# Reordering of small TensorE matmuls in the RWKV chunk recurrence, output and gate stages, and of issue-order hints around the second norm and the w_up stream

A Trainium2 kernel in Tile, reviewed for correctness before it was run.

## The reference

~~~python
import math
import numpy as np
import jax
import jax.numpy as jnp
from jax import lax
D_MODEL = 2048
BATCH = 1
SEQ = 256
DEPTH = 1
RWKV_HEAD_DIM = 64
RWKV_WIDTH = D_MODEL // 2
RWKV_HEADS = RWKV_WIDTH // RWKV_HEAD_DIM
DECAY_LORA = 64
ICLR_LORA = 64
GATE_LORA = 160
RWKV_GN_EPS = 64e-5
NSA_HEAD_DIM = 64
NSA_WIDTH = D_MODEL // 2
NSA_HEADS = NSA_WIDTH // NSA_HEAD_DIM
NSA_KV_HEADS = 4
NSA_GROUP = NSA_HEADS // NSA_KV_HEADS
NSA_KV_WIDTH = NSA_KV_HEADS * NSA_HEAD_DIM
CMP_BLOCK = 32
CMP_STRIDE = 16
SEL_BLOCK = 64
N_SEL = 8
WINDOW = 512
QUERY_BLOCK = 128
REL_BUCKETS = 32
REL_MAX_DIST = 128
D_FF = 4 * D_MODEL
NORM_EPS = 1e-6
NEG_INF = -1e30
FORCE_SCORE = 1e4
RWKV_COLS = 3 * RWKV_WIDTH + DECAY_LORA + ICLR_LORA + GATE_LORA
NSA_COLS = NSA_WIDTH + 6 * NSA_KV_WIDTH + 3 * NSA_HEADS
MERGE_COLS = 2 * D_MODEL
IN_COLS = RWKV_COLS + NSA_COLS + MERGE_COLS
kernel_name = 'rwkv7_nsa_hybrid_block'
def rms_norm(x, g, eps=NORM_EPS):
    xf = x.astype(jnp.float32)
    y = xf * lax.rsqrt(jnp.mean(xf * xf, axis=-1, keepdims=True) + eps)
    return (y * g.astype(jnp.float32)).astype(x.dtype)
def token_shift(p):
    return jnp.pad(p, ((0, 0), (1, 0), (0, 0)))[:, :-1]
def rel_bucket(rel):
    n = jnp.maximum(rel, 0)
    max_exact = REL_BUCKETS // 2
    nf = jnp.maximum(n, max_exact).astype(jnp.float32)
    large = max_exact + (jnp.log(nf / max_exact) / math.log(REL_MAX_DIST / max_exact)
                         * (REL_BUCKETS - max_exact)).astype(jnp.int32)
    large = jnp.minimum(large, REL_BUCKETS - 1)
    return jnp.where(n < max_exact, n, large)
def masked_softmax(s, mask):
    s = jnp.where(mask, s.astype(jnp.float32), NEG_INF)
    p = jax.nn.softmax(s, axis=-1)
    return jnp.where(mask, p, 0.0)
def cmp_to_sel_matrix(T):
    nc = T // CMP_STRIDE - CMP_BLOCK // CMP_STRIDE + 1
    ns = T // SEL_BLOCK
    cs = np.arange(nc) * CMP_STRIDE
    ss = np.arange(ns) * SEL_BLOCK
    lo = np.maximum(cs[:, None], ss[None, :])
    hi = np.minimum(cs[:, None] + CMP_BLOCK, ss[None, :] + SEL_BLOCK)
    return (np.maximum(hi - lo, 0) / CMP_BLOCK).astype(np.float32)
def compress(x, pe, w1, w2):
    B, T, G, hd = x.shape
    n_sub = CMP_BLOCK // CMP_STRIDE
    nc = T // CMP_STRIDE - n_sub + 1
    sub = x.reshape(B, T // CMP_STRIDE, CMP_STRIDE, G, hd)
    blocks = jnp.concatenate([sub[:, j:j + nc] for j in range(n_sub)], axis=2)
    blocks = blocks + pe[:, None, :]
    flat = jnp.moveaxis(blocks, 3, 2).reshape(B, nc, G, CMP_BLOCK * hd)
    return jax.nn.gelu(flat @ w1) @ w2
def rwkv7_mix(p, mu, w0, w2, a0, a2, g2, k_k, k_a, r_k, ln_w, ln_b):
    B, T, _ = p.shape
    H, N, C = RWKV_HEADS, RWKV_HEAD_DIM, RWKV_WIDTH
    p = (p + (token_shift(p) - p) * mu).astype(jnp.float32)
    cuts = np.cumsum([C, C, C, DECAY_LORA, ICLR_LORA]).tolist()
    r, k, v, xw, xa, xg = jnp.split(p, cuts, axis=-1)
    w = -jax.nn.softplus(-(w0 + jnp.tanh(xw) @ w2)) - 0.5
    a = jax.nn.sigmoid(a0 + xa @ a2)
    g = jax.nn.sigmoid(xg) @ g2
    heads = lambda z: z.reshape(B, T, H, N)
    kk = heads(k * k_k)
    kk = kk / jnp.maximum(jnp.sqrt(jnp.sum(kk * kk, axis=-1, keepdims=True)), 1e-12)
    k = heads(k * (1.0 + (a - 1.0) * k_a))
    r, v, a = heads(r), heads(v), heads(a)
    decay = jnp.exp(-jnp.exp(heads(w)))
    seq = tuple(jnp.moveaxis(z, 1, 0) for z in (r, decay, k, v, -kk, kk * a))
    def step(S, inp):
        r_t, w_t, k_t, v_t, a_t, b_t = inp
        sa = jnp.einsum('bhij,bhj->bhi', S, a_t)
        S = S * w_t[:, :, None, :] + sa[..., None] * b_t[:, :, None, :] + v_t[..., None] * k_t[:, :, None, :]
        return S, jnp.einsum('bhij,bhj->bhi', S, r_t)
    S0 = jnp.zeros((B, H, N, N), jnp.float32)
    _, y = lax.scan(step, S0, seq)
    y = jnp.moveaxis(y, 0, 1)
    mean = jnp.mean(y, axis=-1, keepdims=True)
    var = jnp.mean(jnp.square(y - mean), axis=-1, keepdims=True)
    y = ((y - mean) * lax.rsqrt(var + RWKV_GN_EPS)).reshape(B, T, C) * ln_w + ln_b
    bonus = (jnp.sum(r * k * r_k, axis=-1, keepdims=True) * v).reshape(B, T, C)
    return (y + bonus) * g
def nsa_mix(p, pe_k, w1_k, w2_k, pe_v, w1_v, w2_v, q_g, k_g, rel_bias):
    B, T, _ = p.shape
    G, Hg, hd = NSA_KV_HEADS, NSA_GROUP, NSA_HEAD_DIM
    QB = QUERY_BLOCK
    q = p[..., :NSA_WIDTH].reshape(B, T, G, Hg, hd)
    kv = p[..., NSA_WIDTH:NSA_WIDTH + 6 * NSA_KV_WIDTH].reshape(B, T, 6, G, hd)
    gates = jax.nn.sigmoid(p[..., NSA_WIDTH + 6 * NSA_KV_WIDTH:]).reshape(B, T, G, Hg, 3)
    q = rms_norm(q, q_g) * (hd ** -0.5)
    ns = T // SEL_BLOCK
    kc = rms_norm(compress(kv[:, :, 0], pe_k, w1_k, w2_k), k_g[0])
    vc = compress(kv[:, :, 1], pe_v, w1_v, w2_v)
    nc = kc.shape[1]
    ks = rms_norm(kv[:, :, 2], k_g[1]).reshape(B, ns, SEL_BLOCK, G, hd).transpose(0, 3, 1, 2, 4)
    vs = kv[:, :, 3].reshape(B, ns, SEL_BLOCK, G, hd).transpose(0, 3, 1, 2, 4)
    pad = ((0, 0), (WINDOW, 0), (0, 0), (0, 0))
    kw = jnp.pad(rms_norm(kv[:, :, 4], k_g[2]), pad)
    vw = jnp.pad(kv[:, :, 5], pad)
    table = rel_bias.reshape(REL_BUCKETS, G, Hg)
    table_g = jnp.transpose(table, (1, 0, 2))
    cmp_end = jnp.arange(nc) * CMP_STRIDE + CMP_BLOCK - 1
    sel_m = jnp.asarray(cmp_to_sel_matrix(T))
    k_sel = min(N_SEL, ns)
    b_ix = jnp.arange(B)[:, None, None, None]
    g_ix = jnp.arange(G)[None, :, None, None]
    blk = jnp.arange(ns)
    def query_block(i):
        t0 = i * QB
        t = t0 + jnp.arange(QB)
        qb = lax.dynamic_slice_in_dim(q, t0, QB, axis=1)
        gb = lax.dynamic_slice_in_dim(gates, t0, QB, axis=1)
        rel_c = t[:, None] - cmp_end[None, :]
        bias_c = jnp.transpose(table[rel_bucket(rel_c)], (2, 3, 0, 1))
        s_c = jnp.einsum('btghd,bngd->bghtn', qb, kc) + bias_c
        p_c = masked_softmax(s_c, rel_c >= 0)
        o_c = jnp.einsum('bghtn,bngd->btghd', p_c.astype(vc.dtype), vc)
        imp = jnp.einsum('bghtn,nj->bgtj', p_c, sel_m)
        cur = t[:, None] // SEL_BLOCK
        allowed = blk[None, :] <= cur
        forced = (blk[None, :] == 0) | (blk[None, :] == cur) | (blk[None, :] == cur - 1)
        score = jnp.where(forced, FORCE_SCORE, jnp.where(allowed, imp, -1.0))
        _, idx = lax.top_k(score, k_sel)
        kg = ks[b_ix, g_ix, idx]
        vg = vs[b_ix, g_ix, idx]
        pos = idx[..., None] * SEL_BLOCK + jnp.arange(SEL_BLOCK)
        rel_s = t[None, None, :, None, None] - pos
        bias_s = jnp.moveaxis(table_g[g_ix[..., None], rel_bucket(rel_s)], -1, 2)
        s_s = jnp.einsum('btghd,bgtksd->bghtks', qb, kg) + bias_s
        mask_s = (rel_s >= 0)[:, :, None].reshape(B, G, 1, QB, k_sel * SEL_BLOCK)
        p_s = masked_softmax(s_s.reshape(B, G, Hg, QB, k_sel * SEL_BLOCK), mask_s)
        p_s = p_s.reshape(B, G, Hg, QB, k_sel, SEL_BLOCK).astype(vg.dtype)
        o_s = jnp.einsum('bghtks,bgtksd->btghd', p_s, vg)
        kwb = lax.dynamic_slice_in_dim(kw, t0, QB + WINDOW, axis=1)
        vwb = lax.dynamic_slice_in_dim(vw, t0, QB + WINDOW, axis=1)
        kpos = t0 - WINDOW + jnp.arange(QB + WINDOW)
        rel_w = t[:, None] - kpos[None, :]
        mask_w = (rel_w >= 0) & (rel_w < WINDOW) & (kpos[None, :] >= 0)
        bias_w = jnp.transpose(table[rel_bucket(rel_w)], (2, 3, 0, 1))
        s_w = jnp.einsum('btghd,bsgd->bghts', qb, kwb) + bias_w
        p_w = masked_softmax(s_w, mask_w).astype(vwb.dtype)
        o_w = jnp.einsum('bghts,bsgd->btghd', p_w, vwb)
        return gb[..., 0:1] * o_c + gb[..., 1:2] * o_s + gb[..., 2:3] * o_w
    outs = lax.map(query_block, jnp.arange(T // QB))
    return jnp.moveaxis(outs, 0, 1).reshape(B, T, NSA_WIDTH)
def setup_inputs(seed: int = 0) -> dict:
    key = jax.random.key(seed)
    keys = iter(jax.random.split(key, 40))
    nrm = lambda shape, scale: scale * jax.random.normal(next(keys), shape, jnp.float32)
    L, D, hd = DEPTH, D_MODEL, NSA_HEAD_DIM
    return {
        'x': nrm((BATCH, SEQ, D), 1.0),
        'c': nrm((BATCH, D), 1.0),
        'w_ada': nrm((L, D, 6 * D), 0.5 * D ** -0.5),
        'b_ada': nrm((L, 6 * D), 0.01),
        'norm1_g': 1.0 + nrm((L, D), 0.02),
        'norm2_g': 1.0 + nrm((L, D), 0.02),
        'w_in': nrm((L, D, IN_COLS), D ** -0.5),
        'rwkv_mu': jax.random.uniform(next(keys), (L, RWKV_COLS), jnp.float32),
        'rwkv_w0': jax.random.uniform(next(keys), (L, RWKV_WIDTH), jnp.float32, -6.0, -1.0),
        'rwkv_w2': nrm((L, DECAY_LORA, RWKV_WIDTH), 0.1 * DECAY_LORA ** -0.5),
        'rwkv_a0': nrm((L, RWKV_WIDTH), 0.1),
        'rwkv_a2': nrm((L, ICLR_LORA, RWKV_WIDTH), 0.1 * ICLR_LORA ** -0.5),
        'rwkv_g2': nrm((L, GATE_LORA, RWKV_WIDTH), GATE_LORA ** -0.5),
        'rwkv_k_k': 0.85 + nrm((L, RWKV_WIDTH), 0.05),
        'rwkv_k_a': 1.0 + nrm((L, RWKV_WIDTH), 0.05),
        'rwkv_r_k': nrm((L, RWKV_HEADS, RWKV_HEAD_DIM), 0.1),
        'rwkv_ln_w': 1.0 + nrm((L, RWKV_WIDTH), 0.02),
        'rwkv_ln_b': nrm((L, RWKV_WIDTH), 0.01),
        'cmp_pe_k': nrm((L, CMP_BLOCK, hd), 0.02),
        'cmp_w1_k': nrm((L, CMP_BLOCK * hd, hd), (CMP_BLOCK * hd) ** -0.5),
        'cmp_w2_k': nrm((L, hd, hd), hd ** -0.5),
        'cmp_pe_v': nrm((L, CMP_BLOCK, hd), 0.02),
        'cmp_w1_v': nrm((L, CMP_BLOCK * hd, hd), (CMP_BLOCK * hd) ** -0.5),
        'cmp_w2_v': nrm((L, hd, hd), hd ** -0.5),
        'q_norm_g': 1.0 + nrm((L, hd), 0.02),
        'k_norm_g': 1.0 + nrm((L, 3, hd), 0.02),
        'rel_bias': nrm((REL_BUCKETS, NSA_HEADS), 0.5),
        'w_o_rwkv': nrm((L, RWKV_WIDTH, D), RWKV_WIDTH ** -0.5),
        'w_o_nsa': nrm((L, NSA_WIDTH, D), NSA_WIDTH ** -0.5),
        'w_out': nrm((L, D, D), D ** -0.5),
        'w_up': nrm((L, D, D_FF), D ** -0.5),
        'w_down': nrm((L, D_FF, D), D_FF ** -0.5),
    }
def reference(x, c, w_ada, b_ada, norm1_g, norm2_g, w_in, rwkv_mu, rwkv_w0, rwkv_w2, rwkv_a0, rwkv_a2,
              rwkv_g2, rwkv_k_k, rwkv_k_a, rwkv_r_k, rwkv_ln_w, rwkv_ln_b, cmp_pe_k, cmp_w1_k, cmp_w2_k,
              cmp_pe_v, cmp_w1_v, cmp_w2_v, q_norm_g, k_norm_g, rel_bias, w_o_rwkv, w_o_nsa, w_out,
              w_up, w_down):
    D = D_MODEL
    for l in range(DEPTH):
        mod = jnp.einsum('bd,de->be', jax.nn.silu(c), w_ada[l]) + b_ada[l]
        sh1, sc1, gt1, sh2, sc2, gt2 = jnp.split(mod[:, None, :], 6, axis=-1)
        h = rms_norm(x, norm1_g[l]) * (1.0 + sc1) + sh1
        proj = jnp.einsum('btd,dc->btc', h, w_in[l])
        p_rwkv = proj[..., :RWKV_COLS]
        p_nsa = proj[..., RWKV_COLS:RWKV_COLS + NSA_COLS]
        merge_g = jax.nn.sigmoid(proj[..., RWKV_COLS + NSA_COLS:])
        o_a = rwkv7_mix(p_rwkv, rwkv_mu[l], rwkv_w0[l], rwkv_w2[l], rwkv_a0[l], rwkv_a2[l], rwkv_g2[l],
                        rwkv_k_k[l], rwkv_k_a[l], rwkv_r_k[l], rwkv_ln_w[l], rwkv_ln_b[l]).astype(x.dtype)
        o_b = nsa_mix(p_nsa, cmp_pe_k[l], cmp_w1_k[l], cmp_w2_k[l], cmp_pe_v[l], cmp_w1_v[l], cmp_w2_v[l],
                      q_norm_g[l], k_norm_g[l], rel_bias)
        y_a = o_a @ w_o_rwkv[l]
        y_b = o_b @ w_o_nsa[l]
        mixed = merge_g[..., :D] * y_a + merge_g[..., D:] * y_b
        x = x + gt1 * (mixed @ w_out[l])
        h = rms_norm(x, norm2_g[l]) * (1.0 + sc2) + sh2
        x = x + gt2 * (jnp.square(jax.nn.relu(h @ w_up[l])) @ w_down[l])
    return x
_first_inputs = setup_inputs
def setup_inputs(seed=0):
    import zlib
    import numpy as np
    out = dict(_first_inputs(seed))
    spreads = {}
    factors = {'b_ada': 3.578,
     'norm1_g': 8.0,
     'norm2_g': 48.304,
     'rwkv_w2': 64.0,
     'rwkv_a0': 8.0,
     'rwkv_a2': 8.0,
     'rwkv_k_k': 64.0,
     'rwkv_k_a': 7.761,
     'rwkv_ln_w': 64.0,
     'rwkv_ln_b': 64.0,
     'cmp_pe_k': 64.0,
     'cmp_w1_k': 29.776,
     'cmp_w2_k': 30.464,
     'cmp_pe_v': 64.0,
     'q_norm_g': 64.0,
     'k_norm_g': 64.0,
     'rel_bias': 30.488,
     'rwkv_w0': 8.0,
     'cmp_w1_v': 8.0,
     'cmp_w2_v': 8.0,
     'w_o_nsa': 4.774}
    for name, (base, spread) in spreads.items():
        noise = np.random.default_rng([zlib.crc32(name.encode()), seed]).standard_normal(out[name].shape)
        drawn = base * np.exp(spread * noise) if base else spread * noise
        out[name] = jnp.asarray(drawn.astype(out[name].dtype))
    for name, factor in factors.items():
        out[name] = (out[name] * factor).astype(out[name].dtype)
    return out
_drawn_inputs = setup_inputs
def setup_inputs(seed=0):
    import zlib
    import numpy as np
    out = dict(_drawn_inputs(seed))
    spreads = {}
    factors = {'rwkv_w0': 6.142, 'rwkv_w2': 8.0, 'rwkv_k_k': 8.0, 'rwkv_ln_w': 8.0, 'rwkv_ln_b': 8.0}
    for name, (base, spread) in spreads.items():
        noise = np.random.default_rng([zlib.crc32(name.encode()), seed]).standard_normal(out[name].shape)
        drawn = base * np.exp(spread * noise) if base else spread * noise
        out[name] = jnp.asarray(drawn.astype(out[name].dtype))
    for name, factor in factors.items():
        out[name] = (out[name] * factor).astype(out[name].dtype)
    return out
~~~

## The kernel before

This version passed the check below.

Parts that the change does not touch are left out, as marked.

~~~python
import contextlib
import math
from contextlib import ExitStack
import numpy as np
import concourse.bass as bass
import concourse.tile as tile
from concourse import mybir
from concourse._compat import with_exitstack
FT = mybir.dt.float32
FR = mybir.dt.float32r
AF = mybir.ActivationFunctionType
OP = mybir.AluOpType
AX = mybir.AxisListType
T = 256
D = 2048
KC = 16
FF = 8192
NEG = -1e30
C1 = -0.5 * math.exp(-0.5)
P_BADA, P_N1, P_N2, P_MU, P_A0, P_KK, P_KA, P_RK, P_LNW, P_LNB = 0, 96, 112, 128, 155, 163, 171, 179, 187, 195
P_QG, P_KG0, P_KG1, P_KG2, P_PEK, P_PEV, NPRM = 203, 204, 205, 206, 207, 223, 239
C_ID, C_MSK, C_HS, C_ONE, C_BLK, C_CUM, C_SEL, NCST = 0, 128, 192, 224, 225, 353, 609, 737
@with_exitstack
def block_kernel(ctx, tc, a):
# ... lines 25 to 33 left out
    def pool(name, bufs, space=None):
        kw = {"space": space} if space else {}
        return ctx.enter_context(tc.tile_pool(name=name, bufs=bufs, **kw))
# ... lines 37 to 46 left out
    pmm = pool("pmm", 4, bass.MemoryType.PSUM)
    px = pool("px", 4, bass.MemoryType.PSUM)
    dr = pool("dr", 1, bass.MemoryType.DRAM)
    def B16(name, shape, dt=FT):
        return b16.tile(shape, dt, name=name, tag="b16")
    def B8(name, shape, dt=FT):
        return b8.tile(shape, dt, name=name, tag="b8")
    def RAW(name, shape):
        return rawp.tile(shape, FT, name=name, tag="raw")
    def T2(name, shape, dt=FT):
        return t2.tile(shape, dt, name=name, tag="t2")
    def ST(name, shape, dt=FT):
        return stp.tile(shape, dt, name=name, tag="st")
    def PX(name, shape=(128, 512)):
        return px.tile(list(shape), FT, name=name, tag="px")
    def PM(name, shape=(128, 512)):
        return pmm.tile(list(shape), FT, name=name, tag="pm")
    V, S, PE = nc.vector, nc.scalar, nc.tensor
    def act(out, in_, func, **kw):
        return S.activation(out, in_, func, **kw).ins
    def tt(out, x, y, op):
        return V.tensor_tensor(out, x, y, op=op).ins
    def stt(out, x, s, y, op0, op1):
        return V.scalar_tensor_tensor(out, x, s, y, op0=op0, op1=op1).ins
    def ts(out, x, s1, s2, op0, op1):
        V.tensor_scalar(out, x, s1, s2, op0=op0, op1=op1)
    def mm(out, l, r, start=True, stop=True):
        PE.matmul(out, l, r, start=start, stop=stop, skip_group_check=True)
    def mm3(out, lh, ll, rh, rl, start, stop):
        mm(out, lh, rh, start, False)
        mm(out, lh, rl, False, False)
        mm(out, ll, rh, False, stop)
    STREAM = 0
    MAIN = 1 << 20
    START = -(1 << 20)
    tc.cur_priority = START
    sb = sbp.tile([128, D], FT, name="sb", tag="sb")
    crow = B8("crow", [1, D])
    nc.sync.dma_start(crow, a["c"])
    one1 = cst.tile([1, 128], FT, name="one1")
    V.memset(one1, 1.0)
    xn = B16("xn", [128, KC, T])
    xT = a["xT"].rearrange("(k p) t -> p k t", p=128)
    for i in range(4):
        nc.sync.dma_start(xn[:, 4 * i:4 * i + 4], xT[:, 4 * i:4 * i + 4])
    cs = cst.tile([128, C_BLK], FT, name="cs")
    nc.scalar.dma_start(cs, a["consts"][:, 0:C_BLK])
    prm = cst.tile([128, NPRM], FT, name="prm")
    nc.scalar.dma_start(prm, a["params"])
    ident = cs[:, C_ID:C_ID + 128]
    one = cs[:, C_ONE:C_ONE + 1]
    ones = one.to_broadcast([128, 128])
    msk = cs[:, C_MSK:C_MSK + 64]
    eps = cst.tile([128, 3], FT, name="eps")
    for i, e in enumerate((0.0, 1e-6, 64e-5)):
        V.memset(eps[:, i:i + 1], e)
    modc = cst.tile([128, 96], FT, name="modc")
    am = cst.tile([128, 32], FT, name="am")
    pd = cst.tile([128, 64], FT, name="pd")
# ... lines 106 to 111 left out
    for i in range(4):
# ... lines 113 to 116 left out
        stt(o, o, 1.0, ps, OP.add, OP.mult)
    hold = []
    def behind():
        i = hold.pop() if hold else None
        return tc.issue_after(i) if i else contextlib.nullcontext()
    def ada_dot(r, s, start, out):
        with behind():
            V.tensor_tensor_reduce(out=r, in0=r, in1=s, scale=0.5, scalar=start,
                                    op0=OP.mult, op1=OP.add, accum_out=out)
    apb = [B16("ap0", [128, 2, D]), B16("ap1", [128, 2, D])]
    apn = [0]
    SLOTS = 2
# ... lines 129 to 134 left out
    def ada(e):
        part = sm.tile([128, 1], FT, name="adap", tag="sm1")
# ... lines 137 to 146 left out
    def split(raw, hi, lo):
        i = ahold.pop() if ahold else None
        with tc.issue_after(i) if i else contextlib.nullcontext():
            S.copy(hi, raw)
        with behind():
            tt(lo, raw, hi.bitcast(FT), OP.subtract)
    csr = cst.tile([128, NCST - C_BLK], FR, name="csr")
    cst2 = T2("cst2", [128, NCST - C_BLK])
    nc.scalar.dma_start(cst2, a["consts"][:, C_BLK:NCST])
    S.copy(csr, cst2)
    blk, cum, sel = csr[:, 0:128], csr[:, 128:384], csr[:, 384:512]
    def head_sums(ps, jp, x):
# ... lines 159 to 168 left out
    def weights(segs, W):
        with prio(STREAM):
            r = RAW("wr", [128, 2, W])
            for src, c0, w in segs:
                lastw[0] = nc.sync.dma_start(r[:, :, c0:c0 + w], src.rearrange("(k p) c -> p k c", p=128)).ins
            hi = whip.tile([128, 2, W], FR, name="whi", tag="whi")
            lo = wlop.tile([128, 2, W], FR, name="wlo", tag="wlo")
            split(r, hi, lo)
        return hi, lo
    starting = [True]
    later = []
    pace = [0, 0]
    def next_ada(f=ada):
        pace[1] += pace[0]
        while later and pace[1] >= 1:
            pace[1] -= 1
            with prio(STREAM):
                f(later.pop(0))
    def proj(segs_of, W, ms, rhi, rlo, kps, evac, banks=None, first=True, last=True):
        nb = (len(ms) + 1) // 2
        ps = banks or [PM("pp") for _ in range(nb)]
        for i, kp in enumerate(kps):
            hi, lo = weights(segs_of(kp), W)
            next_ada(ada_long if starting[0] else ada)
            todo = [[(k, m) for m in range(len(ms))] for k in range(2)]
            if 0 and i == len(kps) - 1 and nb == 2:
                todo = [[(k, m) for k in range(2) for m in range(len(ms)) if m // 2 == b] for b in range(2)]
            for part in todo:
                for k, m in part:
                    (c0, cw), kc = ms[m], 2 * kp + k
                    o = ps[m // 2][0:cw, (m % 2) * 256:(m % 2) * 256 + 256]
                    mm3(o, hi[:, k, c0:c0 + cw], lo[:, k, c0:c0 + cw], rhi[:, kc], rlo[:, kc],
                        first and i == 0 and k == 0 and m % 2 == 0, last and i == len(kps) - 1 and k == 1)
                yield
        if evac:
            with prio(STREAM):
                for b in range(nb):
                    evac(b, ps[b])
# ... lines 207 to 226 left out
    for k in range(2):
        mm(pss, ones, sqs[:, k], k == 0, k == 1)
    def log_exp(behind):
        with contextlib.ExitStack() as es:
            for i in behind:
                es.enter_context(tc.issue_after(i))
            return S.preload_act_table_set("natural_log_exp_and_others").ins
    def rsqrt(out, x, scale, ep, tmp):
        e0 = {0.0: 0, 1e-6: 1, 64e-5: 2}[ep]
        act(out, x, AF.Ln, scale=scale, bias=eps[0:x.shape[0], e0:e0 + 1])
        i = act(out, out, AF.Exp, scale=-0.5)
        tt(tmp, out, out, OP.mult)
# ... lines 239 to 242 left out
    rs = T2("rs", [128, T])
    with tc.issue_after(log_exp([lastt])):
        rsqrt(rs, pss, 1.0 / D, 1e-6, T2("rst", [128, T]))
    hhi = B16("hhi", [128, KC, T], FR)
# ... lines 247 to 270 left out
    spq = dr.tile([128, 8, T], FT, name="spq")
    pl = cst.tile([128, 3, T], FT, name="pl")
    pvp = [PX("pvp") for _ in range(4)]
    M4 = [(i * 128, 128) for i in range(4)]
    def acc_evac(dst, first, last):
        def f(b, ps):
            d, rows, store = dst(b)
            s = ps[0:rows, 0:d.shape[1] * 256].rearrange("p (m t) -> p m t", t=T)
            if first:
                S.copy(d, s)
            else:
                tt(d, d, s, OP.add)
            if last and store is not None:
                nc.gpsimd.dma_start(store, d)
        return f
# ... lines 286 to 301 left out
    for r, (j0, n) in enumerate(rounds):
        first, last = r == 0, r == len(rounds) - 1
        with prio(START + (1 << 18)):
            stt(am[:, j0:j0 + n], modc[:, 16 + j0:16 + j0 + n], 1.0, prm[:, P_N1 + j0:P_N1 + j0 + n], OP.add, OP.mult)
            lasth = modulate(j0, n, xn)
            if first:
                hold.extend([lasth] * 0 + [None])
        if not last:
            later.extend(e for j in range(j0 + n, sum(rounds[r + 1])) for e in (j, 16 + j))
            pace[:] = [len(later) / (len(groups) * n // 2 - 1), 0]
        for cols, W, ms, dst, banks in groups:
            g = proj(wseg(cols), W, ms, hhi, hlo, range(j0 // 2, (j0 + n) // 2),
                     dst and acc_evac(dst, first, last), banks, first or banks is None, last or banks is None)
            if last and dst and cols[0][0] >= 3360 and W == 512:
                queue.append(g)
# ... lines 317 to 321 left out
    skv = dr.tile([128, 8, T], FT, name="skv")
    sv = dr.tile([128, 2, 512], FT, name="sv")
    sma = dr.tile([128, 16, T], FT, name="sma")
    smb = dr.tile([128, 16, T], FT, name="smb")
# ... lines 326 to 366 left out
    act(twa[0:64], q0[0:64], AF.Tanh)
    S.copy(pl[64:128, 0], q0[64:128])
    q1 = shift_mix(pl[:, 1], 25)
    act(pl[:, 1], q1, AF.Tanh, scale=0.5)
# ... lines 371 to 381 left out
    for t in range(2):
        PE.transpose(ps[:, t * 48:t * 48 + 48], gt[:, t * 128:t * 128 + 128], ident[0:48, 0:48])
    gn = sm.tile([128, 2, 16, 3], FT, name="gn", tag="gn", bufs=1)
    ts(gn.rearrange("p t h b -> p (t h b)"), ps[:, 0:96], 0.5, 0.5, OP.mult, OP.add)
    with prio(STREAM):
        w2a = RAW("w2a", [65, 1024])
        nc.sync.dma_start(w2a, a["w2a"])
# ... lines 389 to 395 left out
    for t in range(2):
        for h in range(2):
            ps = PX("zps")
            mm(ps, twa[:, t * 128:t * 128 + 128], w2a[:, h * 512:h * 512 + 512])
            th, cols = T2("th", [128, 512]), slice(h * 512, h * 512 + 512)
# ... lines 401 to 404 left out
    AR = B16("AR", [128, 64, 2, 32])
    BK = B16("BK", [128, 64, 2, 32])
    for j in range(8):
        ps = PX("gps")
        for t in range(2):
            for k, x in enumerate((thh, thl)):
                mm(ps[:, t * 256:t * 256 + 256], x[:, t, j * 128:j * 128 + 128], cum, t == 0 and k == 0, k == 1)
        v5 = ps.rearrange("p (u v c s) -> p u v c s", u=2, v=2, s=32)
        for u in range(2):
            act(AR[:, j * 8 + 4 * u:j * 8 + 4 * u + 4].rearrange("p c v s -> p v c s"), v5[:, u], AF.Exp, scale=-C1)
            act(BK[:, j * 8 + 4 * u:j * 8 + 4 * u + 4, 0], v5[:, u, 1], AF.Exp, scale=C1)
        if j % 2:
            fill(1)
    dec = cst.tile([128, 64], FT, name="dec")
    V.reciprocal(dec, AR[:, :, 0, 0])
    pace[0] = 0.3
    kkn = B8("kkn", [128, 8, T])
    tha = B8("tha", [128, 8, T])
    with prio(STREAM):
        a2 = RAW("a2", [128, 1024])
        nc.sync.dma_start(a2[64:128], a["a2"])
    for j in range(8):
        S.copy(pk8[:, j], shift_mix(pk8[:, j], 8 + j))
    thas = []
    for jp in range(4):
# ... lines 430 to 447 left out
    ts(ss, ps, 1e-24, None, OP.max, OP.bypass)
    with tc.issue_after(le):
        rsqrt(nr, ss, 1.0, 0.0, sq)
    nr = parts("knp", nr)
# ... lines 452 to 457 left out
    for j in range(8):
        f = T2("kf", [128, T])
        ts(f, tha[:, j], kah[:, j:j + 1], kam[:, j:j + 1], OP.mult, OP.add)
        tt(pk8[:, j], pk8[:, j], f, OP.mult)
        S.copy(pr8[:, j], shift_mix(pr8[:, j], j))
        fill(1)
    def jc(x):
        return x.rearrange("p j (c s) -> p (j c) s", s=32)
    for h in range(4):
        js, cs_ = slice(2 * h, 2 * h + 2), slice(16 * h, 16 * h + 16)
        stt(AR[:, cs_, 0], jc(kkn[:, js]), -1.0, AR[:, cs_, 0], OP.mult, OP.mult)
        tt(AR[:, cs_, 1], jc(pr8[:, js]), AR[:, cs_, 1], OP.mult)
        stt(kkn[:, js], tha[:, js], 1.0, kkn[:, js], OP.add, OP.mult)
        tt(BK[:, cs_, 1], jc(pk8[:, js]), BK[:, cs_, 0], OP.mult)
        stt(BK[:, cs_, 0], jc(kkn[:, js]), 0.5, BK[:, cs_, 0], OP.mult, OP.mult)
        fill(4)
    pace[0] = 0.12
    Lm = B16("Lm", [128, 16, 4, 64])
    for jp in range(4):
        for hh in range(2):
            ps = PX("lps")
            r0 = hh * 64
            for i in range(2):
                j = 2 * jp + i
                for c in range(8):
                    o = ps[(c % 2) * 64:(c % 2) * 64 + 64, i * 256 + (c // 2) * 64:i * 256 + (c // 2) * 64 + 64]
                    mm(o, BK[r0:r0 + 64, j * 8 + c].rearrange("p a s -> p (a s)"),
                       AR[r0:r0 + 64, j * 8 + c].rearrange("p a s -> p (a s)"), i == 0 and c < 2, True)
            o = Lm[:, 4 * jp + hh:4 * jp + hh + 3:2].rearrange("p i q t -> p i (q t)")
            tt(o.rearrange("p i (q t) -> p i q t", t=64), ps.rearrange("p (i q t) -> p i q t", i=2, t=64),
               msk[:, None, None, :].to_broadcast([128, 2, 4, 64]), OP.mult)
    lsc = dr.tile([128, 1024], FT, name="lsc")
    msc = dr.tile([128, 1024], FT, name="msc")
# ... lines 491 to 493 left out
    for c2 in range(2):
        nc.scalar.dma_start(packed(lsc)(c2), Lm[c2 * 64:c2 * 64 + 32, :, :, 0:32].rearrange("p h q t -> p (h q) t"))
    bv = B8("bv", [128, 8, T])
    for jp in range(4):
# ... lines 498 to 510 left out
    for s in range(1, 31):
# ... lines 512 to 515 left out
        last = tt(me[:, 0:s, s + 1:32], me[:, 0:s, s + 1:32], wv, OP.add)
    hold.extend([last] * 8)
    nc.scalar.dma_start(msc, em[:, 1])
    UV = B16("UV", [128, 8, 4, 128])
    for t in range(2):
        for jq in range(2):
            ps = PX("vps")
            for i in range(4):
                PE.transpose(ps[:, i * 128:i * 128 + 128], pv[:, 4 * jq + i, t * 128:t * 128 + 128], ident)
            for c in range(4):
                k0 = (c % 2) * 64 + 32
                S.copy(UV[k0:k0 + 32, 4 * jq:4 * jq + 4, 2 * t + c // 2],
                       ps[c * 32:c * 32 + 32].rearrange("p (i n) -> p i n", i=4))
    fill(2)
    for j in range(8):
        ps = PX("xps")
        for q in range(4):
            for hh in range(2):
                for c2 in range(2):
                    k0, b0 = c2 * 64 + 32, c2 * 64
                    mm(ps[b0:b0 + 32, q * 128 + hh * 64:q * 128 + hh * 64 + 64], Lm[k0:k0 + 32, 2 * j + hh, q, 0:32],
                       UV[k0:k0 + 32, j, q, hh * 64:hh * 64 + 64], q == 0 and hh == 0, True)
        for c2 in range(2):
            S.copy(UV[c2 * 64:c2 * 64 + 32, j].rearrange("p q n -> p (q n)"), ps[c2 * 64:c2 * 64 + 32])
        if j % 2:
            fill(1)
    for j in range(8):
        ps = PX("bkp")
        for q in range(4):
            PE.transpose(ps[:, q * 128:q * 128 + 128],
                         BK[:, j * 8 + 2 * q:j * 8 + 2 * q + 2].rearrange("p c a s -> p (c a s)"), ident)
        S.copy(BK[:, j * 8:j * 8 + 8].rearrange("p c a s -> p (c a s)"), ps)
        fill(0)
    BKn = BK.rearrange("p (j c) a s -> p j (c a s)", j=8).rearrange("p j (q n) -> p j q n", q=4)
    for c2 in range(2):
        nc.scalar.dma_start(Lm[c2 * 64:c2 * 64 + 32, :, :, 0:32].rearrange("p h q t -> p (h q) t"), packed(msc)(c2))
    fill(2)
    g2 = B8("g2", [128, 2, 1024])
# ... lines 554 to 561 left out
    def query_norms():
# ... lines 563 to 568 left out
        rsqrt(r, ps, 1.0 / 64, 1e-6, T2("qt", [128, 512]))
        qr.extend(parts("qrp", r))
    def queries(jp):
        x, ps = query_tile(jp), PX("qb")
        spread(ps, jp, qr)
        for i in range(2):
            stt(rev(qn[:, 2 * jp + i]), fwd(x[:, i]), qg8, fwd(ps[:, i * T:i * T + T]), OP.mult, OP.mult)
    yn = B8("yn", [128, 2, 1024])
    def group_norm(t):
        y3 = yn[:, t].rearrange("p (h n) -> p h n", n=64)
        st = sm.tile([128, 3, 16], FT, name="gst", tag="gst", bufs=2)
        V.tensor_reduce(st[:, 0], y3, axis=AX.X, op=OP.add)
        ts(st[:, 0], st[:, 0], 1.0 / 64, None, OP.mult, OP.bypass)
        tt(y3, y3, st[:, 0][:, :, None].to_broadcast([128, 16, 64]), OP.subtract)
        for h in range(2):
            sq = T2("gsq", [128, 8, 64])
            act(sq, y3[:, 8 * h:8 * h + 8], AF.Square)
            V.tensor_reduce(st[:, 1, 8 * h:8 * h + 8], sq, axis=AX.X, op=OP.add)
        rsqrt(st[:, 0], st[:, 1], 1.0 / 64, 64e-5, st[:, 2])
        tt(y3, y3, st[:, 0][:, :, None].to_broadcast([128, 16, 64]), OP.mult)
    pace[0] = 0.65
    dh = None
    dhs = []
    decv = dec.rearrange("p (j c) -> p j c", c=8)
    for c in range(8):
        q, c2 = c // 2, c % 2
        b0 = c2 * 64
        dhs.append(dh)
        def urows(hh):
            return UV[b0:b0 + 32, :, q, hh * 64:hh * 64 + 64]
        if c:
            for hh in range(2):
                ps = PX("zps")
                for j in range(8):
                    mm(ps[b0:b0 + 32, j * 64:j * 64 + 64], AR[hh * 64:hh * 64 + 64, j * 8 + c, 0], dh[hh * 64:hh * 64 + 64, j],
                       j == 0, True)
                tt(urows(hh), urows(hh), ps[b0:b0 + 32].rearrange("p (j n) -> p j n", j=8), OP.add)
            fill(1)
        for hh in range(2):
            ps = PX("ups")
            for j in range(8):
                mm(ps[b0:b0 + 32, j * 64:j * 64 + 64], Lm[b0:b0 + 32, 2 * j + hh, q, 0:32],
                   UV[b0:b0 + 32, j, q, hh * 64:hh * 64 + 64], j == 0, True)
            S.copy(urows(hh), ps[b0:b0 + 32].rearrange("p (j n) -> p j n", j=8))
        fill(3)
        if c < 7:
            ps = PX("hps")
            for j in range(8):
                for hh in range(2):
                    mm(ps[hh * 64:hh * 64 + 64, j * 64:j * 64 + 64], BKn[b0:b0 + 64, j, q, hh * 64:hh * 64 + 64],
                       UV[b0:b0 + 64, j, q, hh * 64:hh * 64 + 64], j == 0, True)
            dn = T2("dh", [128, 8, 64])
            pv3 = ps.rearrange("p (j n) -> p j n", j=8)
            dnx = decv[:, :, c + 1:c + 2].to_broadcast([128, 8, 64])
            if c:
                tt(dn, dh, pv3, OP.add)
                tt(dn, dn, dnx, OP.mult)
            else:
                tt(dn, pv3, dnx, OP.mult)
            dh = dn
            fill(1)
        if c % 4 == 3:
            t = c // 4
            yv = yn[:, t].rearrange("p (j h n) -> p j h n", h=2, n=64)
            for hh in range(2):
                y1, y2 = PX("y1"), PX("y2")
                for i in range(4):
                    cc = 4 * t + i
                    e0 = (cc % 2) * 64
                    for j in range(8):
                        if cc:
                            mm(y1[i * 32:i * 32 + 32, j * 64:j * 64 + 64], AR[hh * 64:hh * 64 + 64, j * 8 + cc, 1],
                               dhs[cc][hh * 64:hh * 64 + 64, j], j == 0, True)
                        mm(y2[i * 32:i * 32 + 32, j * 64:j * 64 + 64], Lm[e0:e0 + 64, 2 * j + hh, cc // 2, 32:64],
                           UV[e0:e0 + 64, j, cc // 2, hh * 64:hh * 64 + 64], j == 0, True)
                S.copy(yv[:, :, hh], y2.rearrange("p (j n) -> p j n", j=8))
                for p0 in ([32, 64, 96] if t == 0 else [0]):
                    n = 32 if t == 0 else 128
                    yo = yv[p0:p0 + n, :, hh]
                    tt(yo, yo, y1[p0:p0 + n].rearrange("p (j n) -> p j n", j=8), OP.add)
            group_norm(t)
        if c == 1:
            query_norms()
        elif c in (3, 5):
            queries(c - 3)
            queries(c - 2)
    pace[0] = 0.5
    rb = sm.tile([32, 16], FT, name="rb", tag="rb", bufs=1)
    oh = T2("oh", [32, 256])
    nc.scalar.dma_start(rb, a["rel_bias"])
    nc.scalar.dma_start(oh, a["onehot"])
    ps = PX("fps")
    mm(ps[0:16, 0:256], rb, oh)
    ff = T2("ff", [16, 384])
    V.memset(ff, NEG)
    S.copy(ff[:, 0:256], ps[0:16, 0:256])
    fsc = dr.tile([16, 384], FT, name="fsc")
    nc.scalar.dma_start(fsc, ff)
    hk = B16("hk", [128, 16, 256])
    nc.scalar.dma_start(hk, bass.AP(tensor=fsc.tensor, offset=fsc.offset, ap=[[1, 128], [384, 16], [1, 256]]))
    kx = B16("kx", [128, 4096])
    kr = kx[:, 0:2048].rearrange("p (j t) -> p j t", j=8)
    x3 = kx[:, 2048:3968].rearrange("p (v l n) -> p v l n", v=2, l=16)
    nc.scalar.dma_start(kr, skv)
    kvb = B16("kvb", [128, 4096])
    kc = kvb[:, 0:2048].rearrange("p (g b t) -> p g b t", g=4, b=2)
    vs = kvb[:, 2048:3072].rearrange("p (u n) -> p u n", u=2)
    bc = kvb[:, 3072:3584].rearrange("p (u h n) -> p u h n", u=2, h=16)
    pc = kvb[:, 3584:4096].rearrange("p (u h n) -> p u h n", u=2, h=16)
    nc.scalar.dma_start(vs, sv)
    fill(4)
    oa = B16("oa", [128, 2, 8, T], FR)
    for jp in range(4):
        ps, pg = PX("ytp"), PX("gtp")
        ya = T2("ya", [128, 2, T])
        for i in range(2):
            j = 2 * jp + i
            for t in range(2):
                PE.transpose(ps[:, i * T + t * 128:i * T + t * 128 + 128], yn[:, t, j * 128:j * 128 + 128], ident)
        for i in range(2):
            j = 2 * jp + i
            mm(pg[:, i * T:i * T + T], g2[:, 0, j * 128:j * 128 + 128], pl[:, 1], i == 0, False)
            mm(pg[:, i * T:i * T + T], g2[64:96, 1, j * 128:j * 128 + 128], pl[64:96, 2], False, True)
        for i in range(2):
            j = 2 * jp + i
            act(ya[:, i], ps[:, i * T:i * T + T], AF.Identity, scale=prm[:, P_LNW + j:P_LNW + j + 1],
                bias=prm[:, P_LNB + j:P_LNB + j + 1])
        tt(ya, ya, bv[:, 2 * jp:2 * jp + 2], OP.add)
        tt(ya, ya, pg.rearrange("p (a t) -> p a t", a=2), OP.mult)
        split(ya, oa[:, 0, 2 * jp:2 * jp + 2], oa[:, 1, 2 * jp:2 * jp + 2])
        fill(2)
    for kv in range(2):
        for gl in range(2):
            for l2 in range(2):
                for h in range(2):
                    src = kr[gl * 64:gl * 64 + 64, 2 * kv:2 * kv + 2].rearrange(
                        "p g (n l two) -> p two g n l", l=8, two=2)[:, l2, :, h:h + 15]
                    dst = x3[l2 * 64:l2 * 64 + 64, kv, 8 * h:8 * h + 8].rearrange(
                        "p l (gp gl n) -> p gl gp n l", gp=2, gl=2)[:, gl]
                    S.copy(dst, src)
        pe = prm[:, P_PEK + 16 * kv:P_PEK + 16 * kv + 16]
        tt(x3[:, kv], x3[:, kv], pe[:, :, None].to_broadcast([128, 16, 60]), OP.add)
    ps = PX("kp")
    for b in range(2):
        sq = T2("ks", [128, 512])
        act(sq, kr[:, 4 + 2 * b:6 + 2 * b].rearrange("p a t -> p (a t)"), AF.Square)
        head_sums(ps, b, sq)
    r = T2("krr", [64, 512])
    rsqrt(r, ps[0:64], 1.0 / 64, 1e-6, T2("krt", [64, 512]))
    r = parts("krp", r)
# ... lines 719 to 724 left out
    for src in range(2):
        for dst in range(2):
            o = kc[dst * 64:dst * 64 + 64, src:4:2].rearrange("p g b t -> p b g t")
            i = kr[src * 64:src * 64 + 64, 4:8].rearrange("p (b g) t -> p b g t", b=2)
            for b in range(2):
                S.copy(o[:, b], i[:, b])
    def segs(w, c0, n=512):
        return lambda kp: [(w[kp * 256:(kp + 1) * 256, c0:c0 + n], 0, n)]
    gates = []
    def gate(src, b0):
        s = ST("gate", [128, 2, T])
        nc.gpsimd.dma_start(s, src[:, b0:b0 + 2])
        gates.append(act(s, s, AF.Tanh, scale=0.5))
        return s
# ... lines 739 to 750 left out
    w2 = sm.tile([128, 64], FT, name="w2", tag="w2", bufs=1)
# ... lines 752 to 754 left out
    for kv in range(2):
        for l in range(16):
            mm(ps[0:60, kv * 64:kv * 64 + 64], x3[:, kv, l], w1[:, kv, l], kv == 0 and l == 0, l == 15)
    fill(1)
    u = T2("cu", [60, 128])
    S.copy(u, ps[0:60, 0:128])
    u2 = T2("cu2", [60, 128])
    tt(u2, u, u, OP.mult)
# ... lines 763 to 767 left out
    ps = PX("c2p")
    PE.transpose(ps[:, 0:60], u2, ident[0:60, 0:60])
    ut = T2("cut", [128, 60])
    act(ut, ps[:, 0:60], AF.Copy, scale=0.5)
# ... lines 772 to 776 left out
    kss = sm.tile([60, 1], FT, name="kss", tag="kss", bufs=1)
    act(kcn, ps[0:60, 0:64], AF.Square, accum_out=kss)
    kr1 = sm.tile([60, 2], FT, name="kr1", tag="kr1", bufs=1)
    with tc.issue_after(log_exp([gelu])):
        rsqrt(kr1[:, 0:1], kss, 1.0 / 64, 1e-6, kr1[:, 1:2])
    ts(kcn, ps[0:60, 0:64], kr1[:, 0:1], None, OP.mult, OP.bypass)
    vcn = T2("vcn", [60, 64])
    S.copy(vcn, ps2[0:60, 0:64])
    fill(4)
    ps = PX("c5p")
    PE.transpose(ps[0:64, 0:60], kcn, ident[0:60, 0:60])
    kcb = sm.tile([128, 4, 32], FT, name="kcb", tag="kcb", bufs=1)
    V.memset(kcb, 0.0)
    ts(kcb[0:64, :, 0:15], ps[0:64, 0:60].rearrange("p (g n) -> p g n", g=4), prm[0:64, P_KG0:P_KG0 + 1], None, OP.mult, OP.bypass)
    V.tensor_copy(kcb[64:128, :, 16:31], kcb[0:64, :, 0:15])
    vsc = dr.tile([60, 64], FT, name="vsc")
    nc.scalar.dma_start(vsc, vcn)
    vcb = sm.tile([128, 2, 2, 64], FT, name="vcb", tag="vcb", bufs=1)
# ... lines 795 to 804 left out
    for t in range(2):
        for j in range(8):
            mm(ps[:, t * 256 + j * 32:t * 256 + j * 32 + 32], qn[:, j, t * 128:t * 128 + 128],
               kcb[:, j // 2], t == 0 and j == 0, True)
    fill(1)
    pc3 = pc.rearrange("p u h n -> p (u h) n")
    bc3 = bc.rearrange("p u h n -> p (u h) n")
    tt(pc3, ps.rearrange("p (a n) -> p a n", n=16), bc3, OP.add)
    cm = sm.tile([128, 2, 32], FT, name="cm", tag="cm", bufs=1)
# ... lines 814 to 823 left out
    for i in range(4):
        PE.transpose(ps[:, i * 128:i * 128 + 128], kvb[:, 3584 + i * 128:3584 + i * 128 + 128], ident)
    pcT = T2("pcT", [128, 2, 2, 128])
    S.copy(pcT.rearrange("p u f t -> p (u f t)"), ps)
    obh = B8("obh", [128, 8, T], FR)
    obl = B8("obl", [128, 8, T], FR)
    units = [(j, t) for j in range(8) for t in range(2)]
    po = {}
    def softmax(j, t):
        nk = 128 * (t + 1)
        out = []
        for hh in range(2):
# ... lines 836 to 840 left out
            st = sm.tile([128, 2, 2], FT, name="st", tag="sst", bufs=4)
# ... lines 842 to 852 left out
    def turn(t, ps_):
        out = []
        nb = 2 * (t + 1)
        for hh in range(2):
            pt = PX("ptp")
            for i in range(nb):
                b, s = i // (t + 1), i % (t + 1)
                PE.transpose(pt[:, i * 128:i * 128 + 128], ps_[hh][:, b, s * 128:s * 128 + 128], ident)
            pT = T2("pT", [128, 4, 128])
            S.copy(pT[:, 0:nb].rearrange("p i n -> p (i n)"), pt[:, 0:nb * 128])
            out.append(pT)
        return out
    def values_of(j, t, pT):
# ... lines 866 to 869 left out
        for i in range(2 * (t + 1)):
            b, s = i // (t + 1), i % (t + 1)
            for hh in range(2):
                mm(o[hh], vs[:, s, b * 256 + g * 64:b * 256 + g * 64 + 64], pT[hh][:, i], t == 0 and i == 0, False)
        q0 = 32 * (j % 4)
        for hh in range(2):
            mm(o[hh], vcb[q0:q0 + 32, j // 4, hh], pcT[q0:q0 + 32, t, j // 4], False, True)
        if t == 1:
            S.copy(fwd(obh[:, j]), rev(po[j][:, 0:256]))
            tt(fwd(obl[:, j]), rev(po[j][:, 0:256]), fwd(obh[:, j].bitcast(FT)), OP.subtract)
    heads = [0]
    mxs = []
    def y_b(g):
        def ev(b, ps):
            m = 4 * g + 2 * b
            s = gate(smb, m)
            if not mxs:
                mxs.extend((B16("mxh", [128, KC, T], FR), B16("mxl", [128, KC, T], FR)))
            mix = mixes[0]
            stt(s, s, 1.0, ps.rearrange("p (m t) -> p m t", m=2), OP.add, OP.mult)
# ... lines 890 to 900 left out
                    yield
        for g in gs:
            run(g)
    queue.append(y_b_pair())
    pace[0] = 0.3
    last = None
    for u in units + [None]:
        cur = u and (u, softmax(*u))
        fill(1)
        if last:
            (j, t), ps_ = last
            pT = turn(t, ps_)
            fill(1)
            values_of(j, t, pT)
            heads[0] = j + t
        last = cur
    pace[0] = 0.31
    fill(10 ** 6)
    for g in range(2, 4):
        run(y_b(g))
    g1h = sm.tile([128, 16], FT, name="g1h", tag="g1h", bufs=1)
    ts(g1h, modc[:, 32:48], 0.5, None, OP.mult, OP.bypass)
    xm = [B8("xma", [128, 8, T]), B8("xmb", [128, 8, T])]
    sqa = T2("sqa", [128, 2, T])
    sql = T2("sql", [128, 2, T])
    lastsq = [None]
    xn2 = [B8("xn2a", [128, D]), B8("xn2b", [128, D])]
    xtps = []
    def tokens(q, t):
        ps = PX("xtp")
        for i in range(4):
            m = 4 * q + i
            PE.transpose(ps[:, i * 128:i * 128 + 128], xm[m // 8][:, m % 8, t * 128:t * 128 + 128], ident)
        xtps.append((xn2[t][:, q * 512:q * 512 + 512], ps))
    def tokens_out():
        for o, ps in xtps:
            S.copy(o, ps)
        xtps.clear()
    for g in range(4):
        def ev(b, ps, g=g):
            m = 4 * g + 2 * b
            xr = ST("xr", [128, 2, T])
            nc.gpsimd.dma_start(xr, xT[:, m:m + 2])
            o = xm[m // 8][:, m % 8:m % 8 + 2]
            for i in range(2):
                lastst[0] = stt(o[:, i], ps[:, i * T:i * T + T], g1h[:, m + i:m + i + 1], xr[:, i], OP.mult, OP.add)
            if m == 0:
                act(sqa, o, AF.Square)
            elif m == 14:
                ahold.append(act(sql, o, AF.Square))
            else:
                s = ST("sq2", [128, 2, T])
                act(s, o, AF.Square)
                squares.append(s)
                if m < 12:
                    tt(sqa, sqa, squares.pop(), OP.add)
        squares, lastst = [], [None]
        run(proj(segs(a["w_out"], g * 512), 512, M4, mxs[0], mxs[1], range(8), ev))
    with tc.issue_after(lastst[0]):
        lastsq[0] = tt(sqa, sqa, squares.pop(), OP.add)
    le = log_exp(gates)
    ps = PX("ss2")
    for k, x in enumerate((sqa, sql)):
        for i in range(2):
            mm(ps[:, 0:T], ones, x[:, i], k == 0 and i == 0, k == 1 and i == 1)
    rs2 = T2("rs2", [128, T])
    with tc.issue_after(le):
        i = rsqrt(rs2, ps[:, 0:T], 1.0 / D, 1e-6, T2("rst2", [128, T]))
    ahold[:0] = [i, i]
    for q, t in ((0, 0), (0, 1), (1, 0)):
        tokens(q, t)
    am2 = sm.tile([128, 16], FT, name="am2", tag="am2", bufs=1)
    stt(am2, modc[:, 64:80], 1.0, prm[:, P_N2:P_N2 + 16], OP.add, OP.mult)
    h2 = [B16("h2" + x, [128, 2, 8, T], FR) for x in "ab"]
    lows = []
    for j in range(16):
        if j % 2 == 0:
            hf = T2("hf2", [128, 2, T])
        low = [None]
        with tc.issue_after(lows[j - 2]) if j >= 2 else contextlib.nullcontext():
            lasth = affine(hf[:, j % 2], xm[j // 8][:, j % 8], am2[:, j:j + 1], rs2, modc[:, 48 + j:49 + j], h2[j // 8][:, 0, j % 8], h2[j // 8][:, 1, j % 8], low)
        lows.append(low[0])
    assert not later
    later.extend(range(80, 96))
    hold.extend([lastsq[0]] * 3 + [None])
    pace[:] = [1 / 6, 0]
    us = [B16("u%d" % i, [128, KC, T]) for i in range(4)]
    for g in range(16):
        if g == 1:
            with tc.issue_after(lasth):
                tokens_out()
        ps = [(PX if g % 2 else PM)("pu") for _ in range(4)]
        for kp in range(8):
            hi, lo = weights(segs(a["w_up"], g * 512)(kp), 512)
            next_ada()
            order = [(k, m) for k in range(2) for m in range(4)]
            if kp == 7:
                order.sort(key=lambda x: x[1])
            for k, m in order:
                kc, c = 2 * kp + k, slice(m * 128, m * 128 + 128)
                r = h2[kc // 8][:, :, kc % 8]
                mm(ps[m].rearrange("p (x t) -> p x t", x=2), hi[:, k, c], r, kc == 0, False)
                mm(ps[m][:, T:2 * T], lo[:, k, c], r[:, 0], False, kc == 15)
        with prio(STREAM):
            for b in range(2):
                m = 4 * g + 2 * b
                r = T2("relu", [128, 2, T])
                for i in range(2):
                    p = ps[2 * b + i]
                    S.copy(r[:, i], p[:, T:2 * T])
                    tt(r[:, i], r[:, i], p[:, 0:T], OP.add)
                stt(us[m // 16][:, m % 16:m % 16 + 2], r, 0.0, r, OP.max, OP.mult)
# ... lines 1013 to 1015 left out
    ps = PX("gtt")
    PE.transpose(ps[0:16, 0:128], modc[:, 80:96], ident)
    gtr = ST("gtr", [16, 128])
    S.copy(gtr, ps[0:16, 0:128])
    g2r = B8("g2r", [128, D])
    sg2 = dr.tile([16, 128], FT, name="sg2")
# ... lines 1022 to 1024 left out
    for kp in range(32):
# ... lines 1026 to 1029 left out
        for k, h in ([(0, 0), (0, 1), (1, 0), (1, 1)] if kp < 31 else [(0, 0), (1, 0), (0, 1), (1, 1)]):
                kc = 2 * kp + k
                with prio(STREAM):
                    r = RAW("wd", [128, 1024])
                    nc.sync.dma_start(r, a["w_down"][kc * 128:kc * 128 + 128, h * 1024:h * 1024 + 1024])
                    wh = whip.tile([128, 1024], FR, name="wdh", tag="whi")
                    wl = wlop.tile([128, 1024], FR, name="wdl", tag="wlo")
# ... lines 1037 to 1040 left out
                for t, c, l, w in jobs:
                    mm(acc[t][2 * h + c], l[:, k, t * 128:t * 128 + 128], w[:, c * 512:c * 512 + 512],
                       kc == 0 and l is uh and w is wh, kc == 63 and l is ul)
    for h in range(2):
        for t, c in ((0, 2 * h), (0, 2 * h + 1), (1, 2 * h), (1, 2 * h + 1)):
# ... lines 1046 to 1098 left out
def kernel(**inputs):
# ... lines 1100 to 1103 left out
    args = {
        k: nc.dram_tensor("in_" + k, v.shape, mybir.dt.from_np(v.dtype), kind="ExternalInput").ap()
        for k, v in arrays.items()
    }
    args["out"] = nc.dram_tensor("out_0", (T, D), FT, kind="ExternalOutput").ap()
    with tile.TileContext(nc, schedule_with_timeline_sim=True) as tc:
        block_kernel(tc, args)
    r = _run(nc, [{"in_" + k: v for k, v in arrays.items()}], core_ids=[0])
    return r.results[0]["out_0"].reshape(1, T, D)
~~~

## The change

The change interleaves small matmuls so that neighbours land on different row or column tiles of the PE array and can overlap. Both head halves of the state product alternate over two PSUM banks, the two triangular solves share one bank in separate 32-partition quadrants, and the y1/y2 products walk the four chunks inside the head-pair loop. The two full-height gate matmuls are also issued together, ahead of the two short ones. Near the second norm, the token transposes are queued behind the sum-of-squares matmuls, and the first w_up low-part subtractions are spaced behind the norm's own vector work.

~~~diff
--- before.py
+++ after.py
@@ -70,9 +70,9 @@
         return V.scalar_tensor_tensor(out, x, s, y, op0=op0, op1=op1).ins
     def ts(out, x, s1, s2, op0, op1):
         V.tensor_scalar(out, x, s1, s2, op0=op0, op1=op1)
     def mm(out, l, r, start=True, stop=True):
-        PE.matmul(out, l, r, start=start, stop=stop, skip_group_check=True)
+        return PE.matmul(out, l, r, start=start, stop=stop, skip_group_check=True).ins
     def mm3(out, lh, ll, rh, rl, start, stop):
         mm(out, lh, rh, start, False)
         mm(out, lh, rl, False, False)
         mm(out, ll, rh, False, stop)
@@ -596,21 +596,23 @@
         dhs.append(dh)
         def urows(hh):
             return UV[b0:b0 + 32, :, q, hh * 64:hh * 64 + 64]
         if c:
+            ps = [PX("zps") for _ in range(2)]
+            for j in range(8):
+                for hh in range(2):
+                    mm(ps[hh][b0:b0 + 32, j * 64:j * 64 + 64], AR[hh * 64:hh * 64 + 64, j * 8 + c, 0],
+                       dh[hh * 64:hh * 64 + 64, j], j == 0, True)
             for hh in range(2):
-                ps = PX("zps")
-                for j in range(8):
-                    mm(ps[b0:b0 + 32, j * 64:j * 64 + 64], AR[hh * 64:hh * 64 + 64, j * 8 + c, 0], dh[hh * 64:hh * 64 + 64, j],
-                       j == 0, True)
-                tt(urows(hh), urows(hh), ps[b0:b0 + 32].rearrange("p (j n) -> p j n", j=8), OP.add)
+                tt(urows(hh), urows(hh), ps[hh][b0:b0 + 32].rearrange("p (j n) -> p j n", j=8), OP.add)
             fill(1)
+        ps = PX("ups")
+        for j in range(8):
+            for hh in range(2):
+                mm(ps[b0 + 32 * hh:b0 + 32 * hh + 32, j * 64:j * 64 + 64], Lm[b0:b0 + 32, 2 * j + hh, q, 0:32],
+                   UV[b0:b0 + 32, j, q, hh * 64:hh * 64 + 64], j == 0, True)
         for hh in range(2):
-            ps = PX("ups")
-            for j in range(8):
-                mm(ps[b0:b0 + 32, j * 64:j * 64 + 64], Lm[b0:b0 + 32, 2 * j + hh, q, 0:32],
-                   UV[b0:b0 + 32, j, q, hh * 64:hh * 64 + 64], j == 0, True)
-            S.copy(urows(hh), ps[b0:b0 + 32].rearrange("p (j n) -> p j n", j=8))
+            S.copy(urows(hh), ps[b0 + 32 * hh:b0 + 32 * hh + 32].rearrange("p (j n) -> p j n", j=8))
         fill(3)
         if c < 7:
             ps = PX("hps")
             for j in range(8):
@@ -631,12 +633,12 @@
             t = c // 4
             yv = yn[:, t].rearrange("p (j h n) -> p j h n", h=2, n=64)
             for hh in range(2):
                 y1, y2 = PX("y1"), PX("y2")
-                for i in range(4):
-                    cc = 4 * t + i
-                    e0 = (cc % 2) * 64
-                    for j in range(8):
+                for j in range(8):
+                    for i in range(4):
+                        cc = 4 * t + i
+                        e0 = (cc % 2) * 64
                         if cc:
                             mm(y1[i * 32:i * 32 + 32, j * 64:j * 64 + 64], AR[hh * 64:hh * 64 + 64, j * 8 + cc, 1],
                                dhs[cc][hh * 64:hh * 64 + 64, j], j == 0, True)
                         mm(y2[i * 32:i * 32 + 32, j * 64:j * 64 + 64], Lm[e0:e0 + 64, 2 * j + hh, cc // 2, 32:64],
@@ -687,8 +689,10 @@
                 PE.transpose(ps[:, i * T + t * 128:i * T + t * 128 + 128], yn[:, t, j * 128:j * 128 + 128], ident)
         for i in range(2):
             j = 2 * jp + i
             mm(pg[:, i * T:i * T + T], g2[:, 0, j * 128:j * 128 + 128], pl[:, 1], i == 0, False)
+        for i in range(2):
+            j = 2 * jp + i
             mm(pg[:, i * T:i * T + T], g2[64:96, 1, j * 128:j * 128 + 128], pl[64:96, 2], False, True)
         for i in range(2):
             j = 2 * jp + i
             act(ya[:, i], ps[:, i * T:i * T + T], AF.Identity, scale=prm[:, P_LNW + j:P_LNW + j + 1],
@@ -924,14 +928,15 @@
     sqa = T2("sqa", [128, 2, T])
     sql = T2("sql", [128, 2, T])
     lastsq = [None]
     xn2 = [B8("xn2a", [128, D]), B8("xn2b", [128, D])]
-    xtps = []
+    xtps, lastss = [], [None]
     def tokens(q, t):
         ps = PX("xtp")
         for i in range(4):
             m = 4 * q + i
-            PE.transpose(ps[:, i * 128:i * 128 + 128], xm[m // 8][:, m % 8, t * 128:t * 128 + 128], ident)
+            with tc.issue_after(lastss[0]):
+                PE.transpose(ps[:, i * 128:i * 128 + 128], xm[m // 8][:, m % 8, t * 128:t * 128 + 128], ident)
         xtps.append((xn2[t][:, q * 512:q * 512 + 512], ps))
     def tokens_out():
         for o, ps in xtps:
             S.copy(o, ps)
@@ -961,9 +966,9 @@
     le = log_exp(gates)
     ps = PX("ss2")
     for k, x in enumerate((sqa, sql)):
         for i in range(2):
-            mm(ps[:, 0:T], ones, x[:, i], k == 0 and i == 0, k == 1 and i == 1)
+            lastss[0] = mm(ps[:, 0:T], ones, x[:, i], k == 0 and i == 0, k == 1 and i == 1)
     rs2 = T2("rs2", [128, T])
     with tc.issue_after(le):
         i = rsqrt(rs2, ps[:, 0:T], 1.0 / D, 1e-6, T2("rst2", [128, T]))
     ahold[:0] = [i, i]
@@ -981,9 +986,9 @@
             lasth = affine(hf[:, j % 2], xm[j // 8][:, j % 8], am2[:, j:j + 1], rs2, modc[:, 48 + j:49 + j], h2[j // 8][:, 0, j % 8], h2[j // 8][:, 1, j % 8], low)
         lows.append(low[0])
     assert not later
     later.extend(range(80, 96))
-    hold.extend([lastsq[0]] * 3 + [None])
+    hold.extend([None, lows[3], lows[1], lastsq[0]])
     pace[:] = [1 / 6, 0]
     us = [B16("u%d" % i, [128, KC, T]) for i in range(4)]
     for g in range(16):
         if g == 1:
~~~

## The check

The check is the build for the chip, then a run in the instruction-level simulator with its race detector on. The run must end, and the outputs must be finite and agree with the reference within bounds. The ways it can end:

A. it passes
B. a data race: two accesses to the same memory (SBUF, PSUM or DRAM) that nothing orders, a PSUM bank conflict among them
C. a semaphore race: a wait that different increments can meet, or an increment or clear that is not ordered with a wait and can change what the wait sees
D. deadlock or hang: instructions wait on each other for ever, whether the build finds the cycle, the simulator stops, or the run times out
E. NaN or inf turns up in an output or on the way
F. wrong values: finite, but they differ from the reference by more than the check allows
G. a read of memory that was never written or still holds another tile's data, or an access out of bounds
H. the build refuses the kernel: no space, an operand or instruction that the hardware rules do not allow, or a check of the builder such as low-precision accumulation
I. the chip stops the program with an error

## The review, before the run

**`ups`, now one bank for both halves (highest risk).** Half `hh` writes partitions `b0 + 32*hh` to `+32`, with `b0` 0 or 64, so the quadrants are 0/1 or 2/3. Each half issues its own `j == 0` start. The Trainium skill's PSUM page makes the zero region bank × written quadrant, so neither start touches the other's bits. Even a wider clear would be harmless, because each 64-column block is written exactly once and never accumulated. The unchanged `hps` loop already interleaves two starts in one bank.

Both halves read `Lm[b0:b0+32]` and `UV[b0:b0+32]`, so they share a row tile and differ only in column tile. All 16 matmuls now precede both in-place copies. Half 0's copy writes columns 0–63 of each `n` block and half 1's matmuls read columns 64–127, so the order is free. The copy shifts partitions (`b0+32` to `b0`). The passing code already does that in `S.copy(UV[k0:k0 + 32, ...], ps[c * 32:c * 32 + 32]...)`. All 512 columns of the 32 partitions read were written.

**`zps`.** There are two tiles of one full bank each. Row tiles 0 and 64 write the same quadrant but different banks, so there is no collision. Each bank has its own `j == 0` start. The two `tt` calls follow on VectorE, and `ups` reads `UV` after them through tracked dependencies.

**`px` slots.** There are four. A chunk uses two `zps`, one `ups` and one `hps`. The y stage takes two per half. Every `zps` and `ups` release is a copy or add needing only tiles that already have slots, so hold-and-wait is unlikely there; the `hps` release writes a new `dn`, which needs a `t2` slot.

**`y1`/`y2`.** The loop swap puts `i` inside `j`. Quadrant `i` of `y2` always comes from row tile `(i % 2)*64`, because `4*t` is even. Two row tiles therefore never meet in one bank × quadrant, which is the collision the skill's PSUM page reports. `xps` already alternates row tiles 32 and 96 into quadrants 0 and 2 of one bank. `y1` keeps row tile `hh*64`. For `cc == 0` quadrant 0 of `y1` stays unwritten, and the reader still starts at `[32, 64, 96]` for `t == 0`. The `dhs` tiles stay live across both `hh` passes as before.

**`pg`.** `i=0` starts and clears the bank. `i=1` without start overwrites columns 256–511, whose bits are clear. The two 32-row matmuls then add. The order per element is unchanged, so sums are the same.

**`tokens`.** `lastss[0]` is set in the `ss2` loop before the first `tokens` call, so it is never `None` there. `ss2` precedes the `xtp` tiles in the `px` tag anyway. The `ss2` matmuls need `sqa` and `sql`, neither of which needs a transpose. One `ss2` plus three `xtp` tiles is exactly four slots, and `tokens_out()` runs before the `PX` tiles of `g == 1` are requested.

**`hold`.** The list pops from its end, so w_up subtractions 0, 1 and 2 go behind `lastsq[0]`, `lows[1]` and `lows[3]`, and the fourth pop is `None`. With `pace` 1/6 no ada dot pops before the fourth split. `lows[3]` needs `rs2`, `xm`, `modc`, a `t2` slot and the `h2` tile. None of these comes from a w_up raw, hi or lo tile. Raw slots held longer stall only later weight loads; `xr` arrives on the gpsimd queue into `st`. `lastsq[0]` needs only w_out results. No cycle appears.

**`mm` returning `.ins`.** Other engine calls and DMAs use the same attribute. `lows` entries were already valid arguments of `tc.issue_after`.

**Numerics.** No sum is regrouped; outputs should match the previous version.

**Least trust:** the new `hold` order, since `affine` and the pool sizes of `t2`, `rawp`, `whip` and `wlop` are not shown. A slot cycle there would be found at build.

A 91%, B 2%, C 1%, D 3%, E 0.5%, F 1%, G 0.5%, H 1%, I 0%.

Forecast: A.

## The result

The version passed the check. It also gave the right result on a Trainium2 chip.

## Which parts matter

Each of these was run through the same check:

- the change without its part at lines 600 to 612 (from `for hh in range(2):`) of the kernel before: passed the check
- the change without its part at lines 635 to 691 (from `for i in range(4):`) of the kernel before: passed the check

## Why

**Shared `ups` bank.** The review's riskiest place is safe because each half clears its own quadrant. The output is `ps[b0 + 32 * hh:b0 + 32 * hh + 32, ...]` with `b0` 0 or 64, and both halves pass `j == 0` as the start. Half 0 gets quadrant 0 or 2, half 1 quadrant 1 or 3. Each 64-column block is written once, so nothing accumulates and later blocks find their bits clear.

The slip to fear is the start flag of `xps`, `q == 0 and hh == 0`. There `hh` chooses columns. Here it chooses a quadrant, so a flag of that form could leave half 1's quadrant with bits from an earlier tile and let its products add onto stale data. That variant was not run.

**In-place copies of `UV`.** All 16 products now come before both `S.copy(urows(hh), ...)` calls. `urows(hh)` covers only columns `hh * 64` to `hh * 64 + 64` of each block, the same columns that half's matmuls read. Moving half 1's products ahead of half 0's copy therefore changes no operand. Half 1's read from partition `b0 + 32` into `b0` moves data between quadrants; the passing `vps` copies already make such moves, from 64 to 32 for one.

**`zps`.** The two halves read row tiles 0 and 64 and write the same partitions `b0` to `b0 + 32`. `ps = [PX("zps") for _ in range(2)]` gives them separate banks. Each half fills all 512 columns of its bank. Mixing blocks of both halves in one bank, four `j` of each for example, would put two row tiles into one bank and quadrant, which the chip does not arbitrate. That was not run.

**`y1` and `y2`.** Quadrant `i` of `y2` is fed from rows `e0 = (cc % 2) * 64`. Since `cc = 4 * t + i`, `e0` depends on `i` alone, so each quadrant always has one row tile. `y1` keeps `hh * 64` within a tile. Each quadrant still gets its `j == 0` first, apart from the chunk `cc == 0`, which `if cc:` skips in `y1` and which the reader's `[32, 64, 96]` list leaves out.

**`pg`.** `i == 0` starts the bank once, before every other matmul there. The second full-height product overwrites clear columns 256 to 511; the short products then add. Each element keeps its order of terms.

**Issue order.** `lastss[0]` is filled in the `ss2` loop, before `tokens(q, t)` is called, so `tc.issue_after(lastss[0])` has a real instruction. `hold.extend([None, lows[3], lows[1], lastsq[0]])` is popped from its end. The first three w_up subtractions follow instructions earlier in the code, and none of those visibly needs a w_up tile.

**What the runs settle.** The full change passed. It also passed without the part at lines 600 to 612 and, separately, without the part at lines 635 to 691. Each of these two parts can be removed without breaking the rest.

They do not isolate the `tokens` edge or the new `hold` order, which were present in both runs. `affine` and the sizes of the pools `t2`, `rawp`, `whip` and `wlop` are not shown, so the absence of a slot cycle there rests on the passing build alone. No run shown tells whether the matmuls really overlap or how much time is saved.

## On a chip

A simulator pass leaves open how neighbouring matmuls on different row tiles overlap in the array; the Trainium skill's PSUM page says two such writes of one tiling mode into one bank and quadrant raise an error, or at one or two columns silently give wrong sums. The reordered `zps`, `y1` and `y2` loops keep them apart by bank or quadrant, and the chip run reported above gave the right result.

## The review in hindsight

The forecast was right. The deciding step was to ask of the reordered groups in the chunk loop which row tile, bank and quadrant each uses: "Quadrant `i` of `y2` always comes from row tile `(i % 2)*64`, because `4*t` is even", and for `zps` the same quadrant but different banks. Checking that half 0's copy and half 1's matmuls touch separate columns of `UV` closed the other real risk, an in-place update moved across its readers.

One place was closed on narrower ground. For `pg` the review argued only from start bits and order of sums and did not ask about row tiles. The code answers it for the two short products, which both read rows 64 to 96 and so share a row tile; full-height and short products already followed each other in this bank in the version before.

Naming the `hold` order as least trusted was fair, since its helper and the sizes of the SBUF pools it named are not shown, and the runs with a part left out do not single it out.

## What to carry to other kernels

When small matmuls are interleaved to share the PE array, list for each its row tile, bank and 32-partition quadrant. Two row tiles must not write one bank and quadrant at the same time; check also that each quadrant written is covered by a start issued before its other matmuls, and that no later start there clears a sum still open. When an in-place update moves past other readers, compare the exact columns each side touches. When a list of ordering hints is popped from its end, write out which instruction gets which hint and confirm that it points backward in the code.
